# A change to a kernel

A Trainium2 kernel in Tile. Each change is traced through the code before it is run; then its result is given, and at the end why.

## The inputs

From the reference program:

~~~python
D_MODEL = 2048
BATCH = 1
SEQ = 256
DEPTH = 2
N_A = DEPTH // 2
N_B = DEPTH - N_A
MEM_LEN = 256
RET_HEADS = 8
RET_DK = D_MODEL // 16
RET_DV = 2 * RET_DK
RET_CHUNK = 128
RET_THETA_BASE = 10000.0
DIL_CONFIG = ((128, 1), (512, 4), (2048, 16))
DIL_HEADS = 16
DIL_DH = D_MODEL // 16
DIL_BLOCK = 128
MEM_HEADS = 4
MEM_DH = D_MODEL // 8
EPS = 1e-6
RET_QK_W = RET_HEADS * RET_DK
RET_V_W = RET_HEADS * RET_DV
DIL_W = DIL_HEADS * DIL_DH
MEM_W = MEM_HEADS * MEM_DH
MIX_W_A = RET_V_W + MEM_W
MIX_W_B = DIL_W + MEM_W
IN_W_A = 2 * RET_QK_W + 2 * RET_V_W + 2 * MEM_W
IN_W_B = len(DIL_CONFIG) * DIL_W + DIL_W + 2 * MEM_W
KV_W = 2 * len(DIL_CONFIG) * DIL_W
kernel_name = "yoco_retention_dilated_hybrid"
_drawn_inputs = setup_inputs
def setup_inputs(seed: int = 0) -> dict:
    key = jax.random.key(seed)
    ks = jax.random.split(key, 14)
    f32 = jnp.float32
    def w(k, shape, fan_in):
        return jax.random.normal(k, shape, f32) * (fan_in ** -0.5)
    def gain(k, shape):
        return 1.0 + 0.02 * jax.random.normal(k, shape, f32)
    return {
        "x": jax.random.normal(ks[0], (BATCH, SEQ, D_MODEL), f32),
        "mem": jax.random.normal(ks[1], (BATCH, MEM_LEN, D_MODEL), f32),
        "norm_a": gain(ks[2], (N_A, D_MODEL)),
        "w_in_a": w(ks[3], (N_A, D_MODEL, IN_W_A), D_MODEL),
        "w_out_a": w(ks[4], (N_A, MIX_W_A, D_MODEL), MIX_W_A),
        "norm_b": gain(ks[5], (N_B, D_MODEL)),
        "w_in_b": w(ks[6], (N_B, D_MODEL, IN_W_B), D_MODEL),
        "w_out_b": w(ks[7], (N_B, MIX_W_B, D_MODEL), MIX_W_B),
        "w_mem_kv": w(ks[8], (DEPTH, D_MODEL, 2 * MEM_W), D_MODEL),
        "mem_norm_g": gain(ks[9], (D_MODEL,)),
        "kv_norm_g": gain(ks[10], (D_MODEL,)),
        "w_kv": w(ks[11], (D_MODEL, KV_W), D_MODEL),
        "final_norm_g": gain(ks[12], (D_MODEL,)),
    }
def setup_inputs(seed=0):
    import zlib
    import numpy as np
    out = dict(_drawn_inputs(seed))
    spreads = {}
    factors = {'norm_a': 3.069, 'norm_b': 8.0, 'mem_norm_g': 8.0, 'kv_norm_g': 8.0, 'final_norm_g': 2.906}
    for name, (base, spread) in spreads.items():
        noise = np.random.default_rng([zlib.crc32(name.encode()), seed]).standard_normal(out[name].shape)
        drawn = base * np.exp(spread * noise) if base else spread * noise
        out[name] = __import__('jax').numpy.asarray(drawn.astype(out[name].dtype))
    for name, factor in factors.items():
        out[name] = (out[name] * factor).astype(out[name].dtype)
    return out
~~~

## The kernel

This version passes the check below.

~~~python
from collections import deque
from contextlib import ExitStack
import concourse.bass as bass
import concourse.tile as tile
from concourse import mybir
from concourse._compat import with_exitstack
from concourse.masks import make_identity
F32 = mybir.dt.float32
F32R = mybir.dt.float32r
AF = mybir.ActivationFunctionType
ALU = mybir.AluOpType
AX = mybir.AxisListType
P = 128
D = 2048
S = 256
KT = D // P
EPS = 1e-6
ISQ = float(128.0) ** -0.5
AHEAD = 100
RAW = 6
BIG = 30
SPL = 5
@with_exitstack
def yoco_trunk_kernel(
    ctx: ExitStack,
    tc: tile.TileContext,
    x, xt, memt,
    w_ac, w_ar, w_oa, w_b, w_ob, w_mk, w_mv, w_kc, w_vs,
    g_a, g_b, g_mem, g_kv, g_f,
    rope, decay, mask, out,
):
    nc = tc.nc
    pe, act, dve, pool, sp = nc.tensor, nc.scalar, nc.vector, nc.gpsimd, nc.sync
    const = ctx.enter_context(tc.tile_pool(name="const", bufs=1))
    big = ctx.enter_context(tc.tile_pool(name="big", bufs=BIG))
    wraw = ctx.enter_context(tc.tile_pool(name="wraw", bufs=RAW))
    wspl = ctx.enter_context(tc.tile_pool(name="wspl", bufs=SPL))
    tmp = ctx.enter_context(tc.tile_pool(name="tmp", bufs=2))
    small = ctx.enter_context(tc.tile_pool(name="small", bufs=4))
    psum = ctx.enter_context(tc.tile_pool(name="psum", bufs=1, space=bass.MemoryType.PSUM))
    dram = ctx.enter_context(tc.tile_pool(name="dram", bufs=1, space=bass.MemoryType.DRAM))
    turns = {"acc": 0, "att": 0, "spill": 0}
    woven = deque()
    def big_tile(dt=F32):
        return big.tile([P, 4, 256], dt, name="big")
    def big_pair():
        return big_tile(F32R), big_tile(F32R)
    def cols_pair():
        return [big.tile([P, 2, 2, S], F32R, name="big") for _ in range(2)]
    def xh(part, a):
        return part[a // 2][:, a % 2, 0, :]
    def xl(part, a):
        return part[a // 2][:, a % 2, 1, :]
    def xhl(part, a):
        return part[a // 2][:, a % 2].rearrange("p h s -> p (h s)")
    def flat(t):
        return t.rearrange("p a b -> p (a b)")
    def rows(t):
        return flat(t).rearrange("p (t c) -> p t c", t=2)
    def half(t, i):
        return flat(t)[:, i * 512:(i + 1) * 512]
    def two(ps):
        return ps.rearrange("p (a b) -> p a b", a=2)
    def twice(b):
        return b.unsqueeze(1).to_broadcast([P, 2, S])
    def acc_tile(name=None):
        if name is None:
            name = ("acc0", "acc1")[0 if woven else turns["acc"] % 2]
            turns["acc"] += 1
        return psum.tile([P, 2, 2, S], F32, name=name)
    def bank():
        turns["att"] += 1
        if not woven and turns["att"] % 3 == 0:
            return acc_tile("acc2")[:, 0].rearrange("p h s -> p (h s)")
        return psum.tile([P, 512], F32, name="att", bufs=2)
    def split(hi, lo, src):
        act.copy(hi, src)
        dve.tensor_tensor(lo, src, hi.bitcast(F32), ALU.subtract)
    def mm3(o, ah, al, bh, bl, first, last):
        pe.matmul(o, lhsT=ah, rhs=bh, start=first, stop=False, skip_group_check=True)
        pe.matmul(o, lhsT=ah, rhs=bl, start=False, stop=False, skip_group_check=True)
        pe.matmul(o, lhsT=al, rhs=bh, start=False, stop=last, skip_group_check=True)
    pending = deque()
    def step():
        while pending:
            try:
                next(pending[0])
                return
            except StopIteration:
                pending.popleft()
    def drain():
        while pending:
            step()
    def weave(n=1):
        for _ in range(n):
            while woven:
                try:
                    next(woven[0])
                    break
                except StopIteration:
                    woven.popleft()
    gain = const.tile([P, 4, KT], F32, name="gain")
    GA, GB, GM, GK = range(4)
    act.dma_start(out=gain[:, GM, :], in_=g_mem)
    warm = small.tile([P, 2], F32, name="warm", bufs=1)
    dve.memset(warm, 0.0)
    act.activation(warm, warm, AF.Tanh)
    ones = const.tile([P, P], F32, name="ones")
    dve.memset(ones, 1.0)
    warm_ps = bank()
    for _ in range(10):
        pe.matmul(warm_ps[:, 0:P], lhsT=ones, rhs=ones, start=True, stop=True)
    ident = const.tile([P, P], F32, name="ident")
    make_identity(nc, ident)
    mhalf = const.tile([P, 2], F32, name="mhalf")
    dve.memset(mhalf, -0.5)
    for i, g in ((GA, g_a), (GB, g_b), (GK, g_kv)):
        pool.dma_start(out=gain[:, i, :], in_=g)
    rope_t = const.tile([P, 2, S], F32, name="rope_t")
    pool.dma_start(out=rope_t, in_=rope)
    mask_t = const.tile([P, 2, 512], F32, name="mask_t")
    pool.dma_start(out=mask_t, in_=mask)
    class Norm:
        def __init__(self, name):
            self.name = name
            self.n = 0
        def add(self, src):
            for i in range(src.shape[-1] // 512):
                sq = tmp.tile([P, 512], F32, name="sm")
                act.activation(sq, src[:, i * 512:(i + 1) * 512], AF.Square)
                for a in range(2):
                    sv = sq[:, a * S:(a + 1) * S]
                    if self.n == 0:
                        self.sq = const.tile([P, S], F32, name="sqsum")
                        dve.tensor_copy(self.sq, sv)
                    else:
                        dve.tensor_tensor(self.sq, self.sq, sv, ALU.add)
                    self.n += 1
                yield
        def finish(self):
            for _ in range(4):
                yield
            ps = bank()
            for t in range(2):
                pe.matmul(ps[:, t:t + 1], lhsT=self.sq[:, t * P:(t + 1) * P], rhs=ones[:, 0:1],
                          start=(t == 0), stop=(t == 1), skip_group_check=True)
            self.rstd(ps[:, 0:2])
            for _ in range(3):
                yield
            self.spread()
        def rstd(self, ss):
            self.r = const.tile([P, 2], F32, name=f"r_{self.name}")
            dve.tensor_scalar(self.r, ss, 1.0 / D, EPS, ALU.mult, ALU.add)
            pool.tensor_tensor(self.r, self.r, mhalf, ALU.pow)
        def spread(self):
            ps = bank()
            for t in range(2):
                dg = tmp.tile([P, 512], F32, name="p")[:, 0:P]
                dve.tensor_scalar(dg, ident, self.r[:, t:t + 1], None, ALU.mult)
                pe.matmul(ps[:, t * P:(t + 1) * P], lhsT=ones, rhs=dg, start=(t == 0), stop=(t == 1), skip_group_check=True)
            self.b = const.tile([P, S], F32, name="nb", bufs=2)
            act.copy(self.b, ps[:, 0:S])
        def factors(self):
            nm = self.name
            self.bh = const.tile([P, S], F32, name="nbh")
            dve.tensor_scalar(self.bh, self.b, 0.5, None, ALU.mult)
            for f, v in (("hr", 0.5), ("sc", 1.0 / 16.0), ("nsc", -1.0 / 16.0), ("nsd", -ISQ)):
                o = const.tile([P, 2], F32, name=f"{f}_{nm}")
                dve.tensor_scalar(o, self.r, v, None, ALU.mult)
                setattr(self, f, o)
    class SplitCols:
        def __init__(self, src, g):
            self.src, self.g, self.raw, self.parts = src, g, {}, {}
        def load(self, i):
            if i not in self.raw:
                self.raw[i] = big_tile()
                sp.dma_start(out=self.raw[i], in_=self.src[:, i])
            return self.raw[i]
        def halves(self, i):
            if i not in self.parts:
                rv = self.load(i)
                self.parts[i] = part = cols_pair()
                for a in range(4):
                    gs = gain[:, self.g, 4 * i + a:4 * i + a + 1]
                    act.activation(xh(part, a), rv[:, a, :], AF.Copy, scale=gs)
                    dve.scalar_tensor_tensor(xl(part, a), rv[:, a, :], gs, xh(part, a).bitcast(F32), ALU.mult, ALU.subtract)
                    yield
        def __getitem__(self, i):
            for _ in self.halves(i):
                pass
            return self.parts[i]
    class SplitMix:
        def __init__(self):
            self.m, self.parts = {}, {}
        def tile(self, j):
            self.m[j] = big_tile()
            return self.m[j]
        def halves(self, j):
            if j not in self.parts:
                self.parts[j] = part = cols_pair()
                for i in range(2):
                    split(part[i][:, :, 0, :], part[i][:, :, 1, :], self.m[j][:, 2 * i:2 * i + 2, :])
                    yield
        def __getitem__(self, j):
            for _ in self.halves(j):
                pass
            return self.parts[j]
    def split_weights(raw, g, k0, n, wh, wl):
        with tc.high_priority(AHEAD):
            if g is None:
                split(wh, wl, raw)
                return
            w = 1024 // n
            for i in range(n):
                cs = slice(i * w, (i + 1) * w)
                gs = gain[:, g, k0 + i:k0 + i + 1]
                act.activation(wh[:, cs], raw[:, cs], AF.Copy, scale=gs)
                dve.scalar_tensor_tensor(wl[:, cs], raw[:, cs], gs, wh[:, cs].bitcast(F32), ALU.mult, ALU.subtract)
    def weights(src, g, k0, n, keep=False):
        raw = wraw.tile([P, 1024], F32, name="raw")
        sp.dma_start(out=raw, in_=src)
        if keep:
            wh, wl = flat(big_tile(F32R)), flat(big_tile(F32R))
        else:
            wh = wspl.tile([P, 1024], F32R, name="wh")
            wl = wspl.tile([P, 1024], F32R, name="wl")
        split_weights(raw, g, k0, n, wh, wl)
        w = 1024 // n
        return [(wh[:, i * w:(i + 1) * w], wl[:, i * w:(i + 1) * w]) for i in range(n)]
    def dense_cols_first(xs, xsrc, w, evict):
        ps = [acc_tile(), acc_tile()]
        for j in range(4):
            xs.raw[j] = big_tile()
            raw = [wraw.tile([P, 1024], F32, name="raw") for _ in range(2)]
            for a in range(4):
                cs = slice(a * S, (a + 1) * S)
                us = slice((a % 2) * 512, (a % 2) * 512 + 512)
                sp.dma_start(out=xs.raw[j][:, a, :], in_=xsrc[:, j, a, :])
                sp.dma_start(out=raw[a // 2][:, us].rearrange("p (i c) -> p i c", i=2), in_=w[0, :, j, :, cs].rearrange("i p c -> p i c"))
            halves = xs.halves(j)
            for u in range(2):
                wt = wspl.tile([P, 1024], F32R, name="wh")
                lt = wspl.tile([P, 1024], F32R, name="wl")
                for b in range(2):
                    a = 2 * u + b
                    us = slice(b * 512, (b + 1) * 512)
                    next(halves, None)
                    split(wt[:, us], lt[:, us], raw[u][:, us])
                    wh, wl = wt[:, us], lt[:, us]
                    part = xs.parts[j]
                    first, last = j == 0 and a == 0, j == 3 and a == 3
                    for ct in range(4):
                        c2 = slice(ct * P, (ct + 1) * P)
                        o = ps[ct // 2][:, ct % 2]
                        pe.matmul(o.rearrange("p h s -> p (h s)"), lhsT=wh[:, c2], rhs=xhl(part, a),
                                  start=first, stop=False, skip_group_check=True)
                        pe.matmul(o[:, 0, :], lhsT=wl[:, c2], rhs=xh(part, a), start=False, stop=last, skip_group_check=True)
            for _ in halves:
                pass
        for i in range(2):
            evict(i, ps[i])
    def dense_cols(xs, w, c, evict, g=None, name=None):
        for i in range(2):
            if woven and i:
                ps = [psum.tile([P, 512], F32, name="att", bufs=2).rearrange("p (c h s) -> p c h s", c=1, h=2) for _ in range(2)]
                at = [p[:, 0] for p in ps]
            else:
                ps = acc_tile(name if i == 0 else None)
                at = [ps[:, ct] for ct in range(2)]
            for j in range(4):
                part = xs[j]
                for a, (wh, wl) in enumerate(weights(w[c, i, j], g, 4 * j, 4)):
                    first, last = j == 0 and a == 0, j == 3 and a == 3
                    for ct in range(2):
                        cs = slice(ct * P, (ct + 1) * P)
                        pe.matmul(at[ct].rearrange("p h s -> p (h s)"), lhsT=wh[:, cs], rhs=xhl(part, a),
                                  start=first, stop=False, skip_group_check=True)
                        pe.matmul(at[ct][:, 0, :], lhsT=wl[:, cs], rhs=xh(part, a),
                                  start=False, stop=last, skip_group_check=True)
                    if a % 2:
                        step()
                weave((2, 2, 1, 0)[j])
            if woven:
                with tc.high_priority(AHEAD // 2):
                    evict(i, ps)
                weave(3)
            else:
                evict(i, ps)
    def combine(raw, out):
        for jj in range(2):
            x11, x21 = raw[jj][:, :, 0:P], raw[jj][:, :, P:S]
            x12, x22 = raw[jj + 2][:, :, 0:P], raw[jj + 2][:, :, P:S]
            last = {}
            for name, u, v in ((5, x21, x22), (7, x21, x11), (6, x11, 5), (3, x12, 6)):
                d = tmp.tile([P, 4, P], F32, name=("sm", "p")[name % 2 if name != 5 else 0])
                dve.tensor_tensor(d, u, last.get(v) if isinstance(v, int) else v, ALU.subtract)
                last[name] = d
                t = big.tile([P, 2, 4, P], F32R, name="big")
                split(t[:, 0], t[:, 1], d)
                out[name, jj] = t
                yield
    def strassen(parts, comb, w, done, banks=[]):
        if not banks:
            t1, t2 = acc_tile("acc1"), acc_tile("acc2")
            banks.extend(t[:, i].rearrange("p h s -> p (h s)") for t in (t1, t2) for i in range(2))
        def own(kh, t):
            return lambda kt: (xh(parts[2 * kh + kt // 4], kt % 4)[:, t * P:(t + 1) * P], xl(parts[2 * kh + kt // 4], kt % 4)[:, t * P:(t + 1) * P])
        def com(n):
            return lambda kt: (comb[n, kt // 4][:, 0, kt % 4, :], comb[n, kt // 4][:, 1, kt % 4, :])
        def load(q, d):
            t = wraw.tile([P, 1024], F32, name="raw")
            sp.dma_start(out=t, in_=w[q, d])
            return t
        def ahead(f, *args):
            with tc.high_priority(AHEAD):
                f(*args)
        def product(ps, src, x, d, start, stop):
            wh = wspl.tile([P, 1024], F32R, name="wh")
            wl = wspl.tile([P, 1024], F32R, name="wl")
            ahead(split, wh, wl, src)
            for i in range(2):
                h, l = x(2 * d + i)
                cs = slice(i * 512, (i + 1) * 512)
                first, last = start and i == 0, stop and i == 1
                pe.matmul(ps, lhsT=h, rhs=wh[:, cs], start=first, stop=False, skip_group_check=True)
                pe.matmul(ps, lhsT=h, rhs=wl[:, cs], start=False, stop=False, skip_group_check=True)
                pe.matmul(ps, lhsT=l, rhs=wh[:, cs], start=False, stop=last, skip_group_check=True)
        b0, b1, b2, b3 = banks
        banks[:3] = [b2, b0, b1]
        keep = []
        o1, o2 = rows(big_tile()), rows(big_tile())
        for d in range(4):
            w11, w12, w22 = (load(q, d) for q in range(3))
            s1, s2 = flat(big_tile()), flat(big_tile())
            ahead(dve.tensor_tensor, s1, w11, w12, ALU.add)
            ahead(dve.tensor_tensor, w12, w12, w22, ALU.add)
            ahead(dve.tensor_tensor, s2, s1, w22, ALU.add)
            keep.append(s2)
            f, l = d == 0, d == 3
            product(b0, w12, com(7), d, f, l)
            if l:
                with tc.high_priority(2 * AHEAD):
                    c7 = tmp.tile([P, 512], F32, name="p12")
                    act.copy(c7, b0)
            yield
            product(b1, s1, com(5), d, f, l)
            if l:
                with tc.high_priority(2 * AHEAD):
                    c5 = tmp.tile([P, 512], F32, name="p")
                    act.copy(c5, b1)
            yield
            product(b2, w22, com(3), d, f, l)
            yield
            product(b3, w11, own(0, 0), d, f, l)
            if l:
                with tc.high_priority(2 * AHEAD):
                    dve.tensor_tensor(c5, c5, b3, ALU.subtract)
                    dve.tensor_tensor(o1[:, 1, :], b3, c7, ALU.subtract)
                    dve.tensor_tensor(o2[:, 0, :], b2, c5, ALU.add)
                    dve.tensor_tensor(o2[:, 1, :], c7, c5, ALU.add)
            yield
        for d in range(4):
            w21, s2 = load(3, d), keep[d]
            f, l = d == 0, d == 3
            product(b0, s2, com(6), d, f, l)
            if l:
                with tc.high_priority(2 * AHEAD):
                    for o, op in ((o2[:, 0, :], ALU.add), (o2[:, 1, :], ALU.add), (o1[:, 1, :], ALU.subtract)):
                        dve.tensor_tensor(o, o, b0, op)
            yield
            ahead(dve.tensor_tensor, s2, s2, w21, ALU.add)
            product(b1, s2, own(1, 1), d, f, l)
            if l:
                with tc.high_priority(2 * AHEAD):
                    dve.tensor_tensor(o1[:, 1, :], o1[:, 1, :], b1, ALU.add)
            yield
            product(b3, w21, own(1, 0), d, False, l)
            if l:
                with tc.high_priority(2 * AHEAD):
                    act.copy(o1[:, 0, :], b3)
                    done(o1, o2)
            yield
    def dense(xs, w, c, g=None, order=(0, 1, 2, 3), both=None, after=None):
        pt = acc_tile().rearrange("p t h s -> p t (h s)")
        ps = [pt[:, t, :] for t in range(2)]
        n = 4 * len(order)
        k = 0
        late = []
        def row_part(t, part, a, wh, wl, first, last):
            ts = slice(t * P, (t + 1) * P)
            pe.matmul(ps[t], lhsT=xh(part, a)[:, ts], rhs=wh, start=first, stop=False)
            pe.matmul(ps[t], lhsT=xh(part, a)[:, ts], rhs=wl, start=False, stop=False)
            pe.matmul(ps[t], lhsT=xl(part, a)[:, ts], rhs=wh, start=False, stop=last)
        for j in order:
            if len(order) > 4 and j == order[-1]:
                drain()
            part = xs[j]
            for u in range(2):
                keep = both is not None and k >= both
                for a, (wh, wl) in enumerate(weights(w[c, j, u], g, 4 * j + 2 * u, 2, keep), 2 * u):
                    first, last = k == 0, k == n - 1
                    k += 1
                    row_part(0, part, a, wh, wl, first, last)
                    if keep:
                        late.append((1, part, a, wh, wl, first, last))
                    else:
                        row_part(1, part, a, wh, wl, first, last)
                    step()
                    if len(order) > 4 and k % 2 == 0:
                        step()
        if after is not None:
            after(ps[0])
        for args in late:
            row_part(*args)
        return ps
    def fold(out, ps, f=1.0):
        o = two(out)
        parts = [(o[:, c:c + 1], p) for c, p in enumerate(ps)] if isinstance(ps, list) else [(o, ps)]
        for v, p in parts:
            if f == 1.0:
                act.copy(v, p[:, :, 1, :])
                dve.tensor_tensor(v, p[:, :, 0, :], v, ALU.add)
            else:
                act.activation(v, p[:, :, 1, :], AF.Copy, scale=f)
                dve.scalar_tensor_tensor(v, p[:, :, 0, :], f, v, ALU.mult, ALU.add)
    def cols_plain(*job):
        o = big_tile()
        dense_cols(*job[:3], lambda i, ps: fold(half(o, i), ps), *job[3:])
        return o
    def cols_plain2(*job):
        h, l = big_pair()
        def evict(i, ps):
            s_ = tmp.tile([P, 512], F32, name="sm")
            fold(s_, ps)
            split(half(h, i), half(l, i), s_)
        dense_cols(*job[:3], evict, *job[3:])
        return h, l
    def cols_scaled(b, *job, name=None):
        o = big_tile()
        def evict(i, ps):
            fold(half(o, i), ps)
            if b is not None:
                scale_half(o, i, b)
        dense_cols(*job[:3], evict, *job[3:], name=name)
        return o
    def scale_half(o, i, b):
        dve.tensor_tensor(two(half(o, i)), two(half(o, i)), twice(b), ALU.mult)
    def split_big(o):
        h, l = big_pair()
        split(flat(h), flat(l), flat(o))
        return h, l
    def rows_scaled(ps, r):
        o = rows(big_tile())
        for t in range(2):
            act.activation(o[:, t, :], ps[t], AF.Copy, scale=r[:, t:t + 1])
        return o
    def rows_scaled2(ps, r):
        h, l = big_pair()
        h, l = rows(h), rows(l)
        for t in range(2):
            act.activation(h[:, t, :], ps[t], AF.Copy, scale=r[:, t:t + 1])
            dve.scalar_tensor_tensor(l[:, t, :], ps[t], r[:, t:t + 1], h[:, t, :].bitcast(F32), ALU.mult, ALU.subtract)
        return h, l
    def gate_rows(ps, hr):
        o = rows(big_tile())
        for t in range(2):
            act.activation(o[:, t, :], ps[t], AF.Tanh, scale=hr[:, t:t + 1])
            dve.scalar_tensor_tensor(o[:, t, :], o[:, t, :], 1.0, ps[t], ALU.add, ALU.mult)
        return o
    def gate_cols(bh, *job):
        o = big_tile()
        def evict(i, ps):
            hv = half(o, i)
            fold(hv, ps, 0.5 if bh is None else 1.0)
            if bh is not None:
                dve.tensor_tensor(two(hv), two(hv), twice(bh), ALU.mult)
            th = tmp.tile([P, 512], F32, name="sm")
            act.activation(th, hv, AF.Tanh)
            dve.scalar_tensor_tensor(hv, th, 1.0, hv, ALU.add, ALU.mult)
        dense_cols(*job[:3], evict, *job[3:])
        return o
    def rotary(cosr, sinr, *job):
        h, l = big_pair()
        def evict(i, ps):
            z = tmp.tile([P, 512], F32, name="p12")
            fold(z, ps)
            s_ = two(z)
            a = tmp.tile([P, 2, S], F32, name="p")
            b = tmp.tile([P, 2, S], F32, name="sm")
            dve.tensor_tensor(a, s_, twice(cosr), ALU.mult)
            dve.tensor_tensor(b[0:64], s_[64:128], twice(sinr)[64:128], ALU.mult)
            dve.tensor_tensor(b[64:128], s_[0:64], twice(sinr)[0:64], ALU.mult)
            dve.tensor_tensor(flat(a), flat(a), flat(b), ALU.add)
            split(half(h, i), half(l, i), flat(a))
        dense_cols(*job[:3], evict, *job[3:])
        return h, l
    def mem_attention(q, k, v, gt, nrm, m):
        ph, pl = big_pair()
        ps_p = {}
        def scores(t):
            ts = slice(t * P, (t + 1) * P)
            ps = bank()
            for hd in range(2):
                for dt in range(2):
                    i = 2 * hd + dt
                    mm3(ps[:, hd * S:(hd + 1) * S], q[0][:, i, ts], q[1][:, i, ts], k[0][:, i, :], k[1][:, i, :], i == 0, i == 3)
            mx = small.tile([P, 2], F32, name="mx")
            dve.reduce_max(mx, two(ps), AX.X)
            nm = small.tile([P, 2], F32, name="nm")
            dve.tensor_scalar(nm, mx, nrm.nsc[:, t:t + 1], None, ALU.mult)
            p = tmp.tile([P, 512], F32, name="p")
            ls = small.tile([P, 2], F32, name="ls")
            for hd in range(2):
                act.activation(p[:, hd * S:(hd + 1) * S], ps[:, hd * S:(hd + 1) * S], AF.Exp,
                               bias=nm[:, hd:hd + 1], scale=nrm.sc[:, t:t + 1], accum_out=ls[:, hd:hd + 1])
            rl = small.tile([P, 2], F32, name="rl")
            dve.reciprocal(rl, ls)
            for hd in range(2):
                hs = slice(hd * S, (hd + 1) * S)
                dve.tensor_scalar(p[:, hs], p[:, hs], rl[:, hd:hd + 1], None, ALU.mult)
            ps_p[t] = p
        def turn(t):
            pt = bank()
            for i in range(4):
                pe.transpose(pt[:, i * P:(i + 1) * P], ps_p[t][:, i * P:(i + 1) * P], ident)
            pv = pt.rearrange("p (a b) -> p a b", a=4)
            ts = slice(t * P, (t + 1) * P)
            split(ph[:, :, ts], pl[:, :, ts], pv)
        def mixed(hd):
            po = bank()
            for dt in range(2):
                cs = slice(hd * S + dt * P, hd * S + (dt + 1) * P)
                for mt in range(2):
                    mm3(po[:, dt * S:(dt + 1) * S], v[0][:, mt, cs], v[1][:, mt, cs], ph[:, 2 * hd + mt, :], pl[:, 2 * hd + mt, :],
                        dt == 0 and mt == 0, dt == 1 and mt == 1)
            dve.tensor_tensor(half(m, hd), po, half(gt, hd), ALU.mult)
        scores(0)
        yield
        scores(1)
        yield
        yield
        turn(0)
        yield
        turn(1)
        yield
        yield
        mixed(0)
        yield
        mixed(1)
        yield
    def retention(h0, u, q, k, v, gt, hr, m):
        sd, mx = {}, {}
        def scores(i):
            dc = tmp.tile([P, 512], F32, name="sm")
            sp.dma_start(out=dc, in_=decay[h0 + i])
            ps = bank()
            for kt in range(2):
                ks = slice(kt * P, (kt + 1) * P)
                mm3(ps[:, kt * S:(kt + 1) * S], k[0][:, u + i, ks], k[1][:, u + i, ks], q[0][:, u + i, :], q[1][:, u + i, :], kt == 0, kt == 1)
            s = tmp.tile([P, 512], F32, name="p")
            dve.tensor_tensor(s, ps, dc, ALU.mult)
            sh = tmp.tile([P, 2, S], F32R, name="ph")
            sl = tmp.tile([P, 2, S], F32R, name="pl")
            split(flat(sh), flat(sl), s)
            sd[i] = (sh, sl)
        def values(i):
            sh, sl = sd[i]
            es = slice(i * S, (i + 1) * S)
            po = bank()
            for t in range(2):
                ts = slice(t * P, (t + 1) * P)
                for kt in range(2):
                    mm3(po[:, t * S:(t + 1) * S], sh[:, kt, ts], sl[:, kt, ts], v[0][:, kt, es], v[1][:, kt, es],
                        t == 0 and kt == 0, t == 1 and kt == 1)
            sq = small.tile([P, 2], F32, name="sq")
            junk = tmp.tile([P, 512], F32, name="sm")
            for t in range(2):
                act.activation(junk[:, t * S:(t + 1) * S], po[:, t * S:(t + 1) * S], AF.Square, accum_out=sq[:, t:t + 1])
            cf = small.tile([P, 2], F32, name="cf")
            dve.tensor_scalar(cf, sq, 1.0 / 256.0, EPS, ALU.mult, ALU.add)
            pool.tensor_tensor(cf, cf, mhalf[:, 0:2], ALU.pow)
            dve.tensor_tensor(cf, cf, hr, ALU.mult)
            mx[i] = tmp.tile([P, 512], F32, name="p12")
            for t in range(2):
                dve.scalar_tensor_tensor(mx[i][:, t * S:(t + 1) * S], po[:, t * S:(t + 1) * S], cf[:, t:t + 1], gt[:, t, es],
                                         ALU.mult, ALU.mult)
        def turn(i):
            ps = bank()
            for dt in range(2):
                for t in range(2):
                    pe.transpose(ps[:, dt * S + t * P:dt * S + (t + 1) * P], mx[i][:, t * S + dt * P:t * S + (dt + 1) * P], ident)
            act.copy(half(m, i), ps)
        scores(0)
        yield
        scores(1)
        yield
        yield
        values(0)
        yield
        values(1)
        yield
        yield
        turn(0)
        yield
        turn(1)
        yield
    def dilated(q, k, v, gt, nsd, m):
        ps_p, pt_ = {}, {}
        def scores(hd, t):
            ts = slice(t * P, (t + 1) * P)
            ps = bank()
            mm3(ps[:, 0:S], q[0][0][:, hd, ts], q[0][1][:, hd, ts], k[0][0][:, hd, :], k[0][1][:, hd, :], True, False)
            for i in (1, 2):
                pe.matmul(ps[:, P + i * P:2 * P + i * P], lhsT=q[i][:, hd, ts], rhs=k[i][:, hd, ts],
                          start=False, stop=(i == 2), skip_group_check=True)
            sm = tmp.tile([P, 512], F32, name="sm")
            mn = small.tile([P, 1], F32, name="mn")
            dve.tensor_tensor_reduce(out=sm, in0=ps, in1=mask_t[:, t, :], scale=nsd[:, t:t + 1], scalar=3.0e38,
                                     op0=ALU.add, op1=ALU.min, accum_out=mn)
            p = tmp.tile([P, 512], F32, name="p")
            ls = small.tile([P, 1], F32, name="ls1")
            act.activation(p, sm, AF.Exp, bias=mn, scale=-1.0, accum_out=ls)
            rl = small.tile([P, 1], F32, name="rl1")
            dve.reciprocal(rl, ls)
            dve.tensor_scalar(p, p, rl, None, ALU.mult)
            ps_p[hd, t] = p
        def turn(hd, t):
            ts = slice(t * P, (t + 1) * P)
            if t == 0:
                pt_[hd] = (tmp.tile([P, 2, S], F32R, name="ph"), tmp.tile([P, 2, S], F32R, name="pl"),
                           tmp.tile([P, 2, S], F32, name="p12"))
            ph, pl, p12 = pt_[hd]
            pt = bank()
            for i in range(4):
                pe.transpose(pt[:, i * P:(i + 1) * P], ps_p[hd, t][:, i * P:(i + 1) * P], ident)
            pv = pt.rearrange("p (a b) -> p a b", a=4)
            split(ph[:, :, ts], pl[:, :, ts], pv[:, 0:2, :])
            act.copy(p12[:, :, ts], pv[:, 2:4, :])
        def mixed(hd):
            hs = slice(hd * P, (hd + 1) * P)
            ph, pl, p12 = pt_[hd]
            po = bank()[:, 0:S]
            for kt in range(2):
                mm3(po, v[0][0][:, kt, hs], v[0][1][:, kt, hs], ph[:, kt, :], pl[:, kt, :], kt == 0, False)
            for i in (1, 2):
                for t in range(2):
                    ts = slice(t * P, (t + 1) * P)
                    pe.matmul(po[:, ts], lhsT=v[i][:, t, hs], rhs=p12[:, i - 1, ts], start=False, stop=(i == 2 and t == 1),
                              skip_group_check=True)
            dve.tensor_tensor(m[:, hd, :], po, gt[:, hd, :], ALU.mult)
        units = [(hd, t) for hd in range(4) for t in range(2)]
        for n in range(len(units) + 4):
            if n < len(units):
                scores(*units[n])
                yield
            if 0 <= n - 1 < len(units):
                hd, t = units[n - 1]
                turn(hd, t)
                yield
            if n >= 3 and n % 2 == 1 and (n - 3) // 2 < 4:
                mixed((n - 3) // 2)
                yield
    def turn_cols(xr, yt):
        for i in range(2):
            ps = bank()
            for ct in range(2):
                for t in range(2):
                    cs = slice((2 * i + ct) * P, (2 * i + ct + 1) * P)
                    pe.transpose(ps[:, ct * S + t * P:ct * S + (t + 1) * P], xr[:, t, cs], ident)
            act.copy(half(yt, i), ps)
            yield
    class Scaled:
        def __init__(self, g):
            self.g, self.src, self.raw, self.parts, self.gens = g, {}, {}, {}, {}
        def start(self, j):
            self.gens[j] = self.make(j)
            return self.gens[j]
        def make(self, j):
            self.raw[j] = big_tile()
            self.parts[j] = part = cols_pair()
            for i in range(2):
                for a in (2 * i, 2 * i + 1):
                    gs = gain[:, self.g, 4 * j + a:4 * j + a + 1]
                    dve.tensor_scalar(self.raw[j][:, a, :], self.src[j][:, a, :], gs, None, ALU.mult)
                split(part[i][:, :, 0, :], part[i][:, :, 1, :], self.raw[j][:, 2 * i:2 * i + 2, :])
                yield
        def __getitem__(self, j):
            for _ in self.gens[j]:
                pass
            return self.parts[j]
    def spill(t):
        d = dram.tile([P, 1024], F32, name=f"spill{turns['spill']}")
        turns["spill"] += 1
        pool.dma_start(out=d, in_=t)
        return d
    def fetch(d):
        t = big_tile()
        pool.dma_start(out=flat(t), in_=d)
        return t
    n_m, n_x = Norm("m"), Norm("x")
    ms = SplitCols(memt, GM)
    xs = SplitCols(xt, GA)
    def stats_m():
        for i in range(4):
            yield from n_m.add(flat(ms.raw[i]))
        yield from n_m.finish()
        yield
        for i in range(2):
            scale_half(mk0, i, n_m.b)
            yield
        mk_a.append(split_big(mk0))
        yield
    def stats_x():
        for i in range(4):
            yield from n_x.add(flat(xs.raw[i]))
        yield from n_x.finish()
        yield
        n_x.factors()
        dve.tensor_tensor(cosr, cosr, n_x.b, ALU.mult)
        dve.tensor_tensor(sinr, sinr, n_x.b, ALU.mult)
        yield
        for i in range(4):
            yield from xs.halves(i)
    mk_a = []
    cosr, sinr = rope_t[:, 0, :], rope_t[:, 1, :]
    mk0 = big_tile()
    dense_cols_first(ms, memt, w_mk[0, 0:1], lambda i, ps: fold(half(mk0, i), ps))
    pending.append(stats_m())
    mk1 = cols_scaled(None, ms, w_mk[0], 1, name="acc2")
    drain()
    for i in range(2):
        scale_half(mk1, i, n_m.b)
    mk_a.append(split_big(mk1))
    def load_x():
        for i in range(4):
            xs.load(i)
            for _ in range(4):
                yield
    pending.append(load_x())
    pending.append(stats_x())
    mv_a = [rows_scaled2(dense(ms, w_mv[0], c), n_m.r) for c in range(2)]
    drain()
    mix = SplitMix()
    for c in range(2):
        mq = cols_plain2(xs, w_ac, 4 + c)
        gm = gate_cols(n_x.bh, xs, w_ac, 6 + c)
        pending.append(mem_attention(mq, mk_a[c], mv_a[c], gm, n_x, mix.tile(4 + c)))
        pending.append(mix.halves(4 + c))
    for hg in range(2):
        qT = rotary(cosr, sinr, xs, w_ac, hg)
        kT = rotary(cosr, sinr, xs, w_ac, 2 + hg)
        for u in range(2):
            m = 2 * hg + u
            v = rows_scaled2(dense(xs, w_ar, m), n_x.r)
            gt = gate_rows(dense(xs, w_ar, 4 + m), n_x.hr)
            pending.append(retention(2 * m, 2 * u, qT, kT, v, gt, n_x.hr, mix.tile(m)))
            pending.append(mix.halves(m))
    x1, x1d = [], []
    yk, yb = Scaled(GK), Scaled(GB)
    ms2 = SplitCols(memt, GM)
    part = const.tile([P, 2, 4], F32, name="part")
    ORDER = (4, 5, 0, 1, 2, 3)
    for c in range(4):
        xr = rows(big_tile())
        sp.dma_start(out=xr, in_=x[:, :, c * 512:(c + 1) * 512])
        if c > 1:
            pending.append(ms2.halves(2 * c - 4))
            pending.append(ms2.halves(2 * c - 3))
        ps = dense(mix, w_oa, c, order=ORDER)
        for t in range(2):
            dve.tensor_tensor(xr[:, t, :], xr[:, t, :], ps[t], ALU.add)
            junk = tmp.tile([P, 512], F32, name="sm")
            act.activation(junk, xr[:, t, :], AF.Square, accum_out=part[:, t, c:c + 1])
        x1d.append(spill(xr.rearrange("p t c -> p (t c)")))
        x1.append(xr)
    n_y = Norm("y")
    for f, v in (("sc", 1.0 / 16.0), ("nsc", -1.0 / 16.0), ("nsd", -ISQ)):
        o = const.tile([P, 2], F32, name=f"{f}_y")
        dve.memset(o, v)
        setattr(n_y, f, o)
    comb = {}
    def make_y():
        ss = small.tile([P, 2], F32, name="ss")
        dve.tensor_reduce(ss, part, AX.X, ALU.add)
        n_y.rstd(ss)
        yield
        for c in range(4):
            for t in range(2):
                act.activation(x1[c][:, t, :], x1[c][:, t, :], AF.Copy, scale=n_y.r[:, t:t + 1])
            yield
            yk.src[c] = yb.src[c] = big_tile()
            yield from turn_cols(x1[c], yk.src[c])
            yield from yk.start(c)
    pending.append(make_y())
    mk_b = [spill(flat(cols_scaled(n_m.b, ms2, w_mk[1], c))) for c in range(2)]
    mv_b = [spill(rows_scaled(dense(ms2, w_mv[1], c), n_m.r).rearrange("p t c -> p (t c)")) for c in range(2)]
    drain()
    kd, vd = {}, {}
    def done(p):
        def f(o1, o2):
            for n, o in ((2 * p, o1), (2 * p + 1, o2)):
                vd[n // 4, n % 4] = spill(o.rearrange("p t c -> p (t c)"))
        return f
    pending.append(combine(yk.raw, comb))
    for i in range(3):
        for hg in range(4):
            kd[i, hg] = spill(flat(cols_plain(yk, w_kc, 4 * i + hg)))
            if not kd.keys() - {(0, 0)}:
                drain()
                for p in range(6):
                    woven.append(strassen(yk, comb, w_vs[p], done(p)))
    while woven:
        weave()
    mkb2, mvb2 = {}, {}
    def split_big_rows(o):
        h, l = big_pair()
        split(flat(h), flat(l), flat(o))
        return rows(h), rows(l)
    def split_kv(c):
        mkb2[c] = split_big(fetch(mk_b[c]))
        yield
        mvb2[c] = split_big_rows(fetch(mv_b[c]))
        yield
    for j in range(4):
        pending.append(yb.start(j))
    mix = SplitMix()
    for c in range(2):
        pending.append(split_kv(c))
        mq = cols_plain2(yb, w_b, 16 + c)
        drain()
        gm = gate_cols(None, yb, w_b, 18 + c)
        pending.append(mem_attention(mq, mkb2[c], mvb2[c], gm, n_y, mix.tile(4 + c)))
    for hg in range(4):
        q, k, v = [], [], []
        for i in range(3):
            q.append((cols_plain2 if i == 0 else cols_plain)(yb, w_b, 4 * i + hg))
            kk = fetch(kd[i, hg])
            k.append(split_big(kk) if i == 0 else kk)
            vv = fetch(vd[i, hg])
            v.append(split_big_rows(vv) if i == 0 else rows(vv))
        if hg == 3:
            pending.append(mix.halves(4))
            pending.append(mix.halves(5))
        gt = gate_cols(None, yb, w_b, 12 + hg)
        pending.append(dilated(q, k, v, gt, n_y.nsd, mix.tile(hg)))
    x1 = [rows(fetch(d)) for d in x1d]
    part2 = const.tile([P, 2, 4], F32, name="part")
    def finish_chunk(c, t, ps):
        y = x1[c][:, t, :]
        dve.tensor_tensor(y, y, ps, ALU.add)
        junk = tmp.tile([P, 512], F32, name="sm")
        act.activation(junk, y, AF.Square, accum_out=part2[:, t, c:c + 1])
    def gain_chunk(c, t, gf):
        y = x1[c][:, t, :]
        dve.tensor_tensor(y, y, gf, ALU.mult)
    def finish_rows(t, gf):
        ss = small.tile([P, 1], F32, name="ss1")
        dve.tensor_reduce(ss, part2[:, t, :], AX.X, ALU.add)
        r = small.tile([P, 1], F32, name="rf")
        dve.tensor_scalar(r, ss, 1.0 / D, EPS, ALU.mult, ALU.add)
        pool.tensor_tensor(r, r, mhalf[:, 0:1], ALU.pow)
        gain_chunk(3, t, gf)
        for c in range(4):
            y = x1[c][:, t, :]
            if c % 2:
                act.activation(y, y, AF.Copy, scale=r)
            else:
                dve.tensor_scalar(y, y, r, None, ALU.mult)
            sp.dma_start(out=out[:, t, c * 512:(c + 1) * 512], in_=y)
    for c in range(4):
        gf = tmp.tile([P, 512], F32, name="p12")
        sp.dma_start(out=gf, in_=g_f[0:1, c * 512:(c + 1) * 512].broadcast_to([P, 512]))
        if c < 3:
            ps = dense(mix, w_ob, c, order=ORDER)
            for t in range(2):
                finish_chunk(c, t, ps[t])
                gain_chunk(c, t, gf)
        else:
            def first_half(ps0):
                finish_chunk(3, 0, ps0)
                finish_rows(0, gf)
            ps = dense(mix, w_ob, c, order=ORDER, both=12, after=first_half)
            finish_chunk(3, 1, ps[1])
            finish_rows(1, gf)
def _perm(np):
    t = np.arange(S)
    p = (t % 4) * 64 + ((t // 4) % 4) * 16 + t // 16
    order = np.empty(S, np.int64)
    order[p] = t
    return order
def _tables(np):
    f = np.float32
    t = _perm(np)
    inv = (f(1.0) / (f(10000.0) ** np.linspace(0.0, 1.0, 64, dtype=f))).astype(f)
    ang = t.astype(f)[:, None] * inv[None, :]
    c, s = np.cos(ang).T.astype(f), np.sin(ang).T.astype(f)
    rope = np.empty((P, 2, S), f)
    rope[:64, 0], rope[64:, 0] = c, c
    rope[:64, 1], rope[64:, 1] = s, -s
    rel = t[None, :] - t[:, None]
    lg = np.log1p(-(f(2.0) ** (f(-5.0) - np.arange(8, dtype=f)))).astype(np.float64)
    dec = np.where(rel >= 0, np.exp(np.maximum(rel, 0)[None] * lg[:, None, None]), 0.0) * 128.0 ** -0.5
    decay = dec.astype(f).reshape(8, 2, P, S).transpose(0, 2, 1, 3)
    d = t[:, None] - t[None, :]
    ok = [(d >= 0) & (d <= 128)] + [(d >= 0) & (d % n == 0) for n in (4, 16)]
    mask = np.empty((P, 2, 512), f)
    for tt in range(2):
        r = slice(tt * P, (tt + 1) * P)
        mask[:, tt, 0:256] = np.where(ok[0][r], 0.0, -1e30)
        for i in (1, 2):
            mask[:, tt, P + i * P:2 * P + i * P] = np.where(ok[i][r, r], 0.0, -1e30)
    return rope, np.ascontiguousarray(decay), mask
_ORDER = ["x", "xt", "memt", "w_ac", "w_ar", "w_oa", "w_b", "w_ob", "w_mk", "w_mv", "w_kc", "w_vs",
          "g_a", "g_b", "g_mem", "g_kv", "g_f", "rope", "decay", "mask"]
def kernel(x, mem, norm_a, w_in_a, w_out_a, norm_b, w_in_b, w_out_b, w_mem_kv, mem_norm_g, kv_norm_g, w_kv, final_norm_g):
    import numpy as np
    import concourse.bacc as bacc
    from concourse.bass_utils import run_bass_kernel_spmd
    order = _perm(np)
    def cat(w, *spans):
        w = np.asarray(w)
        return np.concatenate([w[:, a:b] for a, b in spans], axis=1)
    def rblocks(w):
        w = np.asarray(w)
        k, c = w.shape
        return w.reshape(k // 512, 2, 2, P, c // 512, 512).transpose(4, 0, 1, 3, 2, 5).reshape(c // 512, k // 512, 2, P, 1024)
    def sblocks(w):
        w = np.asarray(w)
        k, c = w.shape
        w = w.reshape(2, k // 512, 2, P, c // 1024, 2, 512).transpose(4, 0, 5, 1, 3, 2, 6)
        return np.stack([w[:, 0, 0], w[:, 0, 1], w[:, 1, 1], w[:, 1, 0]], axis=1).reshape(c // 1024, 4, k // 512, P, 1024)
    def cblocks(w):
        w = np.asarray(w)
        k, c = w.shape
        return w.reshape(k // 512, 4, P, c // 512, 2, S).transpose(3, 4, 0, 2, 1, 5).reshape(c // 512, 2, k // 512, P, 1024)
    def token_rows(a):
        return a.reshape(2, P, D).transpose(1, 0, 2)
    def token_cols(a):
        return a.T.reshape(4, 4, P, S).transpose(2, 0, 1, 3)
    def col_gain(g):
        return np.asarray(g).reshape(KT, P).T
    xp, mp = np.asarray(x)[0][order], np.asarray(mem)[0]
    rope, decay, mask = _tables(np)
    data = {
        "x": token_rows(xp), "xt": token_cols(xp), "memt": token_cols(mp),
        "w_ac": cblocks(cat(w_in_a[0], (0, 2048), (6144, 8192))), "w_ar": rblocks(cat(w_in_a[0], (2048, 6144))),
        "w_oa": rblocks(w_out_a[0]), "w_b": cblocks(w_in_b[0]), "w_ob": rblocks(w_out_b[0]),
        "w_mk": np.stack([cblocks(cat(w_mem_kv[i], (0, 1024))) for i in range(2)]),
        "w_mv": np.stack([rblocks(cat(w_mem_kv[i], (1024, 2048))) for i in range(2)]),
        "w_kc": cblocks(cat(w_kv, (0, 2048), (4096, 6144), (8192, 10240))),
        "w_vs": sblocks(cat(w_kv, (2048, 4096), (6144, 8192), (10240, 12288))),
        "g_a": col_gain(norm_a[0]), "g_b": col_gain(norm_b[0]), "g_mem": col_gain(mem_norm_g), "g_kv": col_gain(kv_norm_g),
        "g_f": np.asarray(final_norm_g).reshape(1, D), "rope": rope, "decay": decay, "mask": mask,
    }
    nc = bacc.Bacc("TRN2", target_bir_lowering=False, num_devices=1, dynamic_dma_scratch_size=4096)
    arrays, args = {}, []
    for name in _ORDER:
        a = np.ascontiguousarray(data[name])
        arrays[f"in_{name}_dram"] = a
        args.append(nc.dram_tensor(f"in_{name}_dram", a.shape, mybir.dt.from_np(a.dtype), kind="ExternalInput").ap())
    args.append(nc.dram_tensor("out_0_dram", (P, 2, D), F32, kind="ExternalOutput").ap())
    with tile.TileContext(nc) as tc:
        yoco_trunk_kernel(tc, *args)
    r = run_bass_kernel_spmd(nc, [arrays], core_ids=[0])
    got = r.results[0]["out_0_dram"].transpose(1, 0, 2).reshape(S, D)
    res = np.empty_like(got)
    res[order] = got
    return res[None]
~~~

## The check

Each version is built for the chip and then run in the instruction-level simulator with its race detector on. The run must end, and the outputs must be finite and agree with the reference within bounds. A version can fail by a data race, a semaphore race, a deadlock, NaN or inf, wrong values, a read of memory that it has not written, or a refusal by the build. The simulator fills memory that was never written with NaN and refuses most reads of bytes that still belong to an earlier tile. Tile gives a tile its slot at its first write; tiles of one tag take their slots in the order in which the code first writes them, while other ready work may be reordered; a deadlock over slots is found when the kernel is built.

## Change 1, to the kernel above

~~~diff
--- before.py
+++ after.py
@@ -25,7 +25,7 @@
     ctx: ExitStack,
     tc: tile.TileContext,
     x, xt, memt,
-    w_ac, w_ar, w_oa, w_b, w_ob, w_mk, w_mv, w_kc, w_vs,
+    w_ac, w_ar, w_oa, w_b, w_ob, w_mk, w_mv, w_kc, w_vs, w_qs,
     g_a, g_b, g_mem, g_kv, g_f,
     rope, decay, mask, out,
 ):
@@ -41,6 +41,7 @@
     dram = ctx.enter_context(tc.tile_pool(name="dram", bufs=1, space=bass.MemoryType.DRAM))
     turns = {"acc": 0, "att": 0, "spill": 0}
     woven = deque()
+    banks = []
     def big_tile(dt=F32):
         return big.tile([P, 4, 256], dt, name="big")
     def big_pair():
@@ -299,7 +300,7 @@
                 split(t[:, 0], t[:, 1], d)
                 out[name, jj] = t
                 yield
-    def strassen(parts, comb, w, done, banks=[]):
+    def strassen(parts, comb, w, done):
         if not banks:
             t1, t2 = acc_tile("acc1"), acc_tile("acc2")
             banks.extend(t[:, i].rearrange("p h s -> p (h s)") for t in (t1, t2) for i in range(2))
@@ -734,8 +735,7 @@
     def load_x():
         for i in range(4):
             xs.load(i)
-            for _ in range(4):
-                yield
+            yield
     pending.append(load_x())
     pending.append(stats_x())
     mv_a = [rows_scaled2(dense(ms, w_mv[0], c), n_m.r) for c in range(2)]
@@ -811,6 +811,31 @@
                     woven.append(strassen(yk, comb, w_vs[p], done(p)))
     while woven:
         weave()
+    banks.clear()
+    qd = {}
+    def turn_out(o, hg):
+        t = big_tile()
+        yield from turn_cols(o, t)
+        qd[1, hg] = spill(flat(t))
+    def done_q(p):
+        def f(o1, o2):
+            for n, o in enumerate((o1, o2)):
+                turns_q.append(turn_out(o, 2 * p + n))
+        return f
+    combq, turns_q = {}, []
+    for j in range(4):
+        pending.append(yb.start(j))
+    pending.append(combine(yb.raw, combq))
+    for hg in range(4):
+        qd[0, hg] = spill(flat(cols_plain(yb, w_b, hg)))
+        if hg == 0:
+            drain()
+            for p in range(2):
+                woven.append(strassen(yb, combq, w_qs[p], done_q(p)))
+    while woven:
+        weave()
+    banks.clear()
+    pending.extend(turns_q)
     mkb2, mvb2 = {}, {}
     def split_big_rows(o):
         h, l = big_pair()
@@ -821,19 +846,21 @@
         yield
         mvb2[c] = split_big_rows(fetch(mv_b[c]))
         yield
-    for j in range(4):
-        pending.append(yb.start(j))
     mix = SplitMix()
     for c in range(2):
         pending.append(split_kv(c))
-        mq = cols_plain2(yb, w_b, 16 + c)
+        mq = cols_plain2(yb, w_b, 12 + c)
         drain()
-        gm = gate_cols(None, yb, w_b, 18 + c)
+        gm = gate_cols(None, yb, w_b, 14 + c)
         pending.append(mem_attention(mq, mkb2[c], mvb2[c], gm, n_y, mix.tile(4 + c)))
     for hg in range(4):
         q, k, v = [], [], []
         for i in range(3):
-            q.append((cols_plain2 if i == 0 else cols_plain)(yb, w_b, 4 * i + hg))
+            if i < 2:
+                qq = fetch(qd[i, hg])
+                q.append(split_big(qq) if i == 0 else qq)
+            else:
+                q.append(cols_plain(yb, w_b, 4 + hg))
             kk = fetch(kd[i, hg])
             k.append(split_big(kk) if i == 0 else kk)
             vv = fetch(vd[i, hg])
@@ -841,7 +868,7 @@
         if hg == 3:
             pending.append(mix.halves(4))
             pending.append(mix.halves(5))
-        gt = gate_cols(None, yb, w_b, 12 + hg)
+        gt = gate_cols(None, yb, w_b, 8 + hg)
         pending.append(dilated(q, k, v, gt, n_y.nsd, mix.tile(hg)))
     x1 = [rows(fetch(d)) for d in x1d]
     part2 = const.tile([P, 2, 4], F32, name="part")
@@ -910,7 +937,7 @@
         for i in (1, 2):
             mask[:, tt, P + i * P:2 * P + i * P] = np.where(ok[i][r, r], 0.0, -1e30)
     return rope, np.ascontiguousarray(decay), mask
-_ORDER = ["x", "xt", "memt", "w_ac", "w_ar", "w_oa", "w_b", "w_ob", "w_mk", "w_mv", "w_kc", "w_vs",
+_ORDER = ["x", "xt", "memt", "w_ac", "w_ar", "w_oa", "w_b", "w_ob", "w_mk", "w_mv", "w_kc", "w_vs", "w_qs",
           "g_a", "g_b", "g_mem", "g_kv", "g_f", "rope", "decay", "mask"]
 def kernel(x, mem, norm_a, w_in_a, w_out_a, norm_b, w_in_b, w_out_b, w_mem_kv, mem_norm_g, kv_norm_g, w_kv, final_norm_g):
     import numpy as np
@@ -944,7 +971,7 @@
     data = {
         "x": token_rows(xp), "xt": token_cols(xp), "memt": token_cols(mp),
         "w_ac": cblocks(cat(w_in_a[0], (0, 2048), (6144, 8192))), "w_ar": rblocks(cat(w_in_a[0], (2048, 6144))),
-        "w_oa": rblocks(w_out_a[0]), "w_b": cblocks(w_in_b[0]), "w_ob": rblocks(w_out_b[0]),
+        "w_oa": rblocks(w_out_a[0]), "w_b": cblocks(cat(w_in_b[0], (0, 2048), (4096, 10240))), "w_qs": sblocks(cat(w_in_b[0], (2048, 4096))), "w_ob": rblocks(w_out_b[0]),
         "w_mk": np.stack([cblocks(cat(w_mem_kv[i], (0, 1024))) for i in range(2)]),
         "w_mv": np.stack([rblocks(cat(w_mem_kv[i], (1024, 2048))) for i in range(2)]),
         "w_kc": cblocks(cat(w_kv, (0, 2048), (4096, 6144), (8192, 10240))),
~~~

### Trace

1. The diff, in order.
 - Signature, `_ORDER`, `data`: new DRAM input `w_qs`; `w_b` loses columns 2048:4096.
 - `banks` moves from a default argument of `strassen` to a closure list.
 - `load_x` yields once per tile instead of four times (tag `big`, timing only).
 - New block after the first weave: `banks.clear()`, `turn_out`, `done_q`, `yb.start(j)`, `combine(yb.raw, combq)`, four `cols_plain` spilled to `qd[0, hg]`, two Strassen runs, `pending.extend(turns_q)`. Tags `big`, `wraw`, `wspl`, `tmp`, `acc0..2`, `att`, new DRAM spills.
 - The old `yb.start` loop goes; `w_b` block indices become 12+c, 14+c, 4+hg, 8+hg.
 - In the `hg` loop, q for i=0 and i=1 is fetched from DRAM instead of computed.

2. Indices. The new `w_b` is columns 0:2048 and 4096:10240, in blocks of 512: 0-3 q0, 4-7 q2, 8-11 gate, 12-13 memory query, 14-15 memory gate. All four new indices match. `sblocks` of 2048 columns gives (2, 4, 4, 128, 1024), so `w_qs[p]` for p = 0, 1 is in range, and `w[q, d]` is [128, 1024], the shape of `raw`. The order of names in `_ORDER` equals that of the signature.

3. Layout of q1. `o1`, `o2` hold column groups 2p and 2p+1 in token rows, as for `vd`. `turn_cols` puts column block 2i+ct at `half(yt, i)` with offset ct*256 + t*128, so the tile is [P, head, token], which is what `q[i][:, hd, ts]` reads. `t` is fully written before `spill`. The transposes are fp32 into fp32 PSUM with the fp32 `ident`. Numerically q1 gains the Strassen sums on top of the same three split products; nothing printed makes that plainly too coarse.

4. `banks`. The list is mutated (`extend`, slice assignment), never rebound, so the closure works. After `clear()`, the first `next` of the new Strassen takes fresh tiles acc1 and acc2. While `woven` is non-empty, `acc_tile` uses acc0 and `bank` uses att, so the eight banks are acc0 2, acc1 2, acc2 2, att 2. Groups that share a bank are not introduced: each of b0..b3 is one 512-column bank. The Trainium skill's PSUM page says that a start clears the written bits over the whole 2 KiB bank, and each product's start falls on its own bank. This closes.

5. `combine(yb.raw, combq)` reads raw[jj+2]. Are the entries there? `pending` is FIFO and the four `yb` generators stand ahead of it; each sets `raw[j]` at its first trip. They are exhausted before `combine` begins.

6. Slots of `big` (30) in the new Strassen phase. yb.parts 8, combq 8, yb.raw 4 until combined, keep 4, s1 1, o1/o2 2, `cols_plain` 1: 28. On the second run raw is dead but the first run's o1/o2 wait for `turn_out`: 8+8+4+1+2+2+1 = 26. Both fit.

7. `load_x`. At worst ms.parts 8, mk_a 4, xs.raw 4, mv pairs 4, xs.parts 8 give 28. `stats_x` still follows `load_x` in `pending`, so each `xs.raw[i]` exists before it is read. Fits.

8. The four `turn_out` generators stand before `split_kv(0)` in `pending`; they are finished by the `drain()` after the first memory query at the latest. `qd[1, hg]` is set before any fetch.

9. The `hg` loop. Before, `cols_plain2` and `cols_plain` for i = 0, 1 each ran 16 `step()` calls, which emitted the preceding `dilated` (20 yields) among the matmuls. `fetch` and `split_big` call no `step()`. Question: how many `big` tiles does the code write before `dilated(hg-1)` is emitted, and do they fit?

10. hg=0. yb.parts 8, m[4] 1, the pending `mem_attention` for c=1 holds mq 2, mk 2, mv 2, gm 1: 16. The q, k, v pairs and q1, k1, v1 add 9: 25. Its ph, pl, m[5] and q2's o bring 29. It fits; the attention is emitted during q2.

11. hg=1 at entry. Nothing of `dilated(0)` has been emitted, since it was appended after `gate_cols`. Held: yb.parts 8; m[4], m[5] 2 (their `halves` come only at hg=3); hg 0's q 2+1+1, k 2+1+1, v 2+1+1, gt 1, so 13. Total 23.

12. The writes of hg=1, in code order, without a step:
 - qq0 24, pair 26, qq0 released 25;
 - kk0 26, pair 28, kk0 released 27;
 - vv0 28, pair 30, vv0 released 29;
 - qq1 (`qd[1, 1]`) 30;
 - kk1 (`kd[1, 1]`) needs a 31st.
The fetch of kk1 must wait for a release.

13. Can reordered work release one? Tiles of the six pairs and qq1 feed `dilated(1)`, and yb.parts feeds later matmuls. m[4] and m[5] wait for hg=3. That leaves hg 0's 13, which go when `dilated(0)` has read them for all four heads. Its instructions are later in the code, but scores need only `sm`, `p`, `small` and PSUM, so they may run ahead.

14. How far do they get? `p` has two slots: unit n needs `turn` of unit n-2. `ph`, `pl`, `p12` have two each: units 0-3 fill them for heads 0 and 1. `turn` of unit 4 (head 2) needs `ph` of head 0 released, thus `mixed(0)` run. Scores of unit 6 need that turn. So head 3's scores never read q and k, and no q, k, v or gt of hg 0 is released.

15. What does `mixed(0)` need? It ends in `dve.tensor_tensor(m[:, hd, :], po, gt[:, hd, :], ALU.mult)`, the first write of m[0], another tile of tag `big`. In code order that write is after kk1 and vv1, so it gets its slot after them; besides, all 30 are held. kk1 waits for `dilated(0)`, and `dilated(0)` waits for m[0], which stands behind kk1. The cycle is closed.

16. Did the earlier order avoid it? At hg=1 it held 23; in the first 8 steps of `cols_plain2`, `dilated(0)` was emitted through `mixed(0)`, so m[0] took slot 24 before the q pair's first write. That is the difference.

17. Weighing. Steps 2 to 8 find layout, indices, PSUM and Strassen slots in order. The slot cycle at hg=1 rests on counts alone, 31 of 30, on every schedule that keeps the order within a tag. It is found when the kernel is built, before any value is computed. The forecast is a deadlock over `big` slots.

Verdict before the run: it deadlocks (chance of passing: 5 in 100).

### Result

The version deadlocked.

~~~text
DeadlockException: Deadlock detected!
Tile big_13555 (needed by I-13556, InstDMACopy from kernel.py::699) is waiting for a slot of tag 'big' (without tag= or offset=, a tile's tag is its name) of pool 'big' (bufs=30); all of that tag's slots are held by big_10568, big_10569, big_10593, big_10594, big_10626, big_10627, big_10659, big_10660, big_12553, big_13039, big_13042, big_13043, big_13048, big_13049, big_13054, big_13055, big_13058, big_13060, big_13062, big_13064, big_13341, big_13343, big_13345, big_13537, big_13538, big_13543, big_13544, big_13549, big_13550, big_13553.
Tile att_13881 (needed by I-13882, InstMatmult from kernel.py::81) is waiting for a slot of tag 'att' (without tag= or offset=, a tile's tag is its name) of pool 'psum' (bufs=2); all of that tag's slots are held by att_13739, att_13861.
Tile acc1_13948 (needed by I-13955, InstMatmult from kernel.py::277) is waiting for a slot of tag 'acc1' (without tag= or offset=, a tile's tag is its name) of pool 'psum' (bufs=1); all of that tag's slots are held by acc1_13560.
Tile wh_14110 (needed by I-14112, InstTensorCopy from kernel.py::78) is waiting for a slot of tag 'wh' (without tag= or offset=, a tile's tag is its name) of pool 'wspl' (bufs=5); all of that tag's slots are held by wh_13951, wh_13996, wh_14038, wh_14060, wh_14088.
Tile acc0_14085 (needed by I-14092, InstMatmult from kernel.py::277) is waiting for a slot of tag 'acc0' (without tag= or offset=, a tile's tag is its name) of pool 'psum' (bufs=1); all of that tag's slots are held by acc0_13753.
Tile acc2_14220 (needed by I-14221, InstMatmult from kernel.py::81) is waiting for a slot of tag 'acc2' (without tag= or offset=, a tile's tag is its name) of pool 'psum' (bufs=1); all of that tag's slots are held by acc2_13982.
[cut]
~~~

## Trying a fix

Steps 12 and 15 found it. `big_13555` is the `kd[1, 1]` fetch, `big_13553` the `qd[1, 1]` fetch; all 30 `big` slots are held. `dilated(0)`, including the write of m[0], must be emitted first. The one remaining projection, moved ahead of the fetches, supplies the steps.

~~~diff
--- before.py
+++ after.py
@@ -856,4 +856,6 @@
     for hg in range(4):
         q, k, v = [], [], []
+        q2 = cols_plain(yb, w_b, 4 + hg)
+        drain()
         for i in range(3):
             if i < 2:
@@ -861,5 +863,5 @@
                 q.append(split_big(qq) if i == 0 else qq)
             else:
-                q.append(cols_plain(yb, w_b, 4 + hg))
+                q.append(q2)
             kk = fetch(kd[i, hg])
             k.append(split_big(kk) if i == 0 else kk)
~~~

At hg=1 the 23 held tiles plus m[0] and the output of `q2` make 25, and at hg=3 the count is 27; m[hg-1] is written before that output. After `drain()` the attention can finish and free 13 tiles without a later `big` slot. The gate at hg=3 stays at or below 28. What remains is a hidden fault, mainly wrong values from the Strassen q1, whose layout and indices recount correctly. Chance of passing: 88 in 100.

The patched version passed the check.

The run confirms that with `dilated(hg-1)` emitted before the fetches the build finds slots, and that q1 from Strassen stays within bounds; the patched version was not run on a chip. The patch cures the fault for the check. The words "must be emitted first" before that run are too strict about `dilated(0)` as a whole: `m[0]` has to take its slot early, and the passing kernel had emitted only eight of the 20 advances before the next `big` tile was written. The patch gives up interleaving the last four of the 20 advances with the gate's matmuls, and it puts the fetches behind the moved projection in the code. No run tested `drain()` apart from the moved line.

## Why change 1 failed

The rule is stated under "The check": a tile takes its slot at its first write, in code order within a tag. A deferred generator's output therefore queues behind every tile of that tag whose first write the code emits sooner. In the passing kernel `cols_plain2(yb, w_b, 4 * i + hg)` called `step()`, and its first eight steps emitted `dilated(0)` through `mixed(0)`, so `m[0]` took its slot early.

On a chip. The build stops while the instructions are being ordered, so no program exists and nothing reaches a chip.

The trace in hindsight. Steps 12 and 15 decided it, and both hold. Step 13 says six pairs where `hg` 1 has three, of six tiles. Step 14 names the wrong stop: `ph` is released by the matmuls of `mixed(0)`, which do not need `m[0]`. In tag `att`, what the missing `m[0]` pins is the bank `po` of `mixed(0)` and of `mixed(1)`, and the waiting tile of tag `att` likely shows that stop. Its conclusion that head 3's scores never run still holds. The failing build gave out the `big` slots of the phases in steps 6 and 7, since it reached the fetches of `hg` 1, but it computed no values; the patched version, which keeps the lines of steps 2 to 8, passed.

To carry over. When calls that advance deferred generators are removed or moved, as when computed operands are replaced by fetches, check which generators they used to advance, and count the tag's live slots up to the next point that emits them, including output tiles first written by the deferred work.
